# A change to a kernel

A Trainium2 kernel in raw Bass. Each change is traced through the code before it is run; then its result is given, and at the end why.

## The inputs

From the reference program:

~~~python
D_MODEL = 1024
BATCH = 1
SEQ = 512
DEPTH = 1
D_CONV = D_MODEL
CONV_WIDTH = 3
HEAD_DIM = 64
N_HEADS = D_MODEL // HEAD_DIM
N_KV_HEADS = N_HEADS // 8
GROUP = N_HEADS // N_KV_HEADS
WINDOW = 128
BLOCK = 128
N_BUCKETS = 32
MAX_DISTANCE = 128
D_FF = 4 * D_MODEL
EPS = 1e-6
NEG_INF = -1e30
Q_COLS = N_HEADS * HEAD_DIM
KV_COLS = N_KV_HEADS * HEAD_DIM
IN_COLS = 3 * D_CONV + Q_COLS + 2 * KV_COLS + 2 * D_MODEL
SPLITS = (D_CONV, 2 * D_CONV, 3 * D_CONV,
          3 * D_CONV + Q_COLS,
          3 * D_CONV + Q_COLS + KV_COLS,
          3 * D_CONV + Q_COLS + 2 * KV_COLS,
          3 * D_CONV + Q_COLS + 2 * KV_COLS + D_MODEL)
kernel_name = "hybrid_conv_swa_gated_block"
_drawn_inputs = setup_inputs
def setup_inputs(seed: int = 0) -> dict:
    key = jax.random.key(seed)
    ks = jax.random.split(key, 14)
    f32 = jnp.float32
    nrm = lambda k, shape, scale: jax.random.normal(k, shape, f32) * scale
    return {
        "x": nrm(ks[0], (BATCH, SEQ, D_MODEL), 1.0),
        "attn_norm_g": 1.0 + nrm(ks[1], (DEPTH, D_MODEL), 0.05),
        "w_in": nrm(ks[2], (DEPTH, D_MODEL, IN_COLS), D_MODEL ** -0.5),
        "conv_w": nrm(ks[3], (DEPTH, CONV_WIDTH, D_CONV), CONV_WIDTH ** -0.5),
        "w_conv_out": nrm(ks[4], (DEPTH, D_CONV, D_MODEL), D_CONV ** -0.5),
        "attn_sinks": nrm(ks[5], (DEPTH, N_HEADS), 0.5),
        "rel_bias": nrm(ks[6], (N_BUCKETS, N_HEADS), 0.5),
        "w_attn_out": nrm(ks[7], (DEPTH, Q_COLS, D_MODEL), Q_COLS ** -0.5),
        "w_o": nrm(ks[8], (DEPTH, D_MODEL, D_MODEL), D_MODEL ** -0.5),
        "mlp_norm_g": 1.0 + nrm(ks[9], (DEPTH, D_MODEL), 0.05),
        "w_up": nrm(ks[10], (DEPTH, D_MODEL, D_FF), D_MODEL ** -0.5),
        "w_down": nrm(ks[11], (DEPTH, D_FF, D_MODEL), D_FF ** -0.5),
        "final_norm_g": 1.0 + nrm(ks[12], (D_MODEL,), 0.05),
    }
def setup_inputs(seed=0):
    import zlib
    import numpy as np
    out = dict(_drawn_inputs(seed))
    spreads = {}
    factors = {'attn_sinks': 8.0}
    for name, (base, spread) in spreads.items():
        noise = np.random.default_rng([zlib.crc32(name.encode()), seed]).standard_normal(out[name].shape)
        drawn = base * np.exp(spread * noise) if base else spread * noise
        out[name] = __import__('jax').numpy.asarray(drawn.astype(out[name].dtype))
    for name, factor in factors.items():
        out[name] = (out[name] * factor).astype(out[name].dtype)
    return out
~~~

## The kernel

This version passes the check below. Parts that the changes do not touch are left out, as marked.

~~~python
from contextlib import ExitStack
import numpy as np
import concourse.bass as bass
from concourse import mybir
F32 = mybir.dt.float32
F32R = mybir.dt.float32r
ALU = mybir.AluOpType
ACT = mybir.ActivationFunctionType
P = 128
D = 1024
T = 512
KT = D // P
TB = T // P
# ... lines 14 to 27 left out
STAGES = 13
# ... lines 29 to 76 left out
    before = [m for m in range(n) if slots[m] == slots[n]]
# ... lines 78 to 83 left out
    if s > AO:
        return 9 + 3 * (up_no(s) - 4) + k
    return 3 * s - max(s - 1, 0) + k - (1 if seeded(s) else 0)
def copied_no(s, k):
    return 3 * up_no(s) + k
def home_of(s, name):
    if s == GC:
        return {"B11": 6, "B12": 13, "T3": 13, "T2": 2, "B21": 1, "B22": 1, "T4": 3, "T1": 10}[name]
    if name == "T4":
        return 6 if s < WO else 14 if s == WO else (12, 6)[(s - WO) % 2]
    if s == GA and name == "T1":
        return 13
    turn = {"T3": 0, "B12": 0, "B21": 1, "T1": 2}
    if name in turn:
        return (3, 4, 5 if s == AO else 10)[(s + turn[name]) % 3] if s < WO else (9, 10, 11)[(s - 3 + turn[name]) % 3]
    return {"B11": 0, "B22": 1, "T2": 2}[name] if s < WO else {"B11": 7, "B22": 1, "T2": 8}[name]
def frees(engine, half, t):
    return sum(FREES[KINDS[x]][half] == engine for x in range(t + 1))
class Pass:
    def __init__(self, reg, first, end):
        self.reg, self.first, self.end = reg, first, end
def at(f, x, step, it):
    if isinstance(it, int):
        return f(x + step * it)
    v = [f(x + step * i) for i in range(it.first, it.end)]
    slope = v[1] - v[0]
    assert all(b - a == slope for a, b in zip(v, v[1:]))
    return it.reg * slope + (v[0] - slope * it.first)
def keys_of(n):
    return ((1,), P) if isinstance(n, int) and n == 0 else ((0, 1), 0)
def index(it):
    return it if isinstance(it, int) else it.reg
def first_of(it):
    return it if isinstance(it, int) else it.first
def build(nc, x, attn_norm_g, w_in, conv_w, w_conv_out, attn_sinks, rel_bias, w_attn_out, w_o,
          mlp_norm_g, w_up, w_down, final_norm_g, out):
    ctx = ExitStack()
    with ctx:
        base = -(-nc.sbuf_base // 64) * 64
        top = [base]
        def place(name, shape, dt=F32, offset=None):
            size = 4 * int(np.prod(shape[1:]))
            if offset is None:
                offset = top[0]
                top[0] = -(-(offset + size) // 64) * 64
            return nc.alloc_sbuf_tensor_at(name, shape, dt, offset=offset)
        ring_at = top[0]
        raw = [place(f"raw{i}", [P, 1024]) for i in range(4)]
        wgt = [place(f"wgt{i}", [P, 2, 2048], F32R) for i in range(3)]
        h_at = top[0]
        h = place("h", [P, 2, KT, T], F32R)
        gates = place("gates", [P, 2, KT, T], offset=h_at)
        qa_at = top[0]
        qa = place("qa", [P, KT, T])
        y = place("y", [P, KT, T])
        one_at = top[0]
        bias = place("bias", [P, HEADS, 2 * P])
        qs = place("qs", [P, KT, 2, P], F32R)
        khi = place("khi", [P, KV, T], F32R)
        vnat = place("vnat", [P, TB, KV * HD])
        xn = place("xn", [P, TB, D], offset=one_at)
        mixed = place("mixed", [P, KT, T], offset=one_at)
        hid = place("hid", [P, KT, T], offset=one_at)
        res = place("res", [P, TB, D], offset=one_at + 4 * KT * T)
        top[0] = max(top[0], one_at + 4 * 2 * KT * T)
        two_at = top[0]
        klo = place("klo", [P, KV, T], F32R)
        pr = place("pr", [P, 2, 4, 2 * P])
        pt = place("pt", [P, 2, 2, 4 * P], F32R)
        vs = place("vs", [P, 2, KV, 2, HD], F32R)
        pv_low = place("pv_low", [HD, T])
        slot_at = [two_at + 2 * KT * T * i for i in range(3)] + [one_at + 6 * KT * T, two_at + 6 * KT * T]
        s_hi_tile = [place(f"s_hi_tile{i}", [P, 4, 2 * P], F32R, offset=o) for i, o in enumerate(slot_at)]
        s_lo_tile = [place(f"s_lo_tile{i}", [P, 4, 2 * P], F32R, offset=o + 2 * 4 * 4 * P) for i, o in enumerate(slot_at)]
        top[0] = max(top[0], two_at + 4 * 2 * KT * T)
        top[0] = max(top[0], two_at + 4 * 2 * KT * T)
        ta_at = top[0]
        ta = place("ta", [P, 2, T])
        tz_at = top[0]
        tz = place("tz", [P, 2, T + 2])
# ... lines 164 to 169 stand in the diff
        gfin = place("gfin", [P, D], offset=ty_at)
        BUF = 4 * 2048
        ring = [ring_at + BUF * i for i in range(8)]
        one, two = ([o + BUF * i for i in range(4)] for o in (one_at, two_at))
        home_at = [ring[7], ring[3], ring[1], ring[6], one[2], one[3], ring[4],
                   ring[1], qa_at + BUF, qa_at, ring[2], ring[7], ring[6], two[3], qa_at + 2 * BUF]
        high_at = [ring[5], ring[0]]
        home_raw = [place(f"home_raw{i}", [P, 2048], offset=o) for i, o in enumerate(home_at)]
        home_lo = [place(f"home_lo{i}", [P, 2048], F32R, offset=o) for i, o in enumerate(home_at)]
        high = [place(f"high{i}", [P, 2048], F32R, offset=o) for i, o in enumerate(high_at)]
        h2_at = [h_at, h_at + BUF, qa_at + 2 * BUF, qa_at + 3 * BUF, h_at + 2 * BUF, two[3], h_at + 3 * BUF]
        h2_hi = [place(f"h2_hi{i}", [P, 4, 2 * P], F32R, offset=o) for i, o in enumerate(h2_at)]
        h2_lo = [place(f"h2_lo{i}", [P, 4, 2 * P], F32R, offset=o + BUF // 2) for i, o in enumerate(h2_at)]
        h2_sum = [place(f"h2_sum{i}", [P, 4, 2 * P], offset=o + BUF // 2) for i, o in enumerate(h2_at)]
        h2_a11, h2_a12, h2_a21, h2_a22 = (place(n, [P, 4, 2 * P], offset=o) for n, o in (
            ("h2_a11", h2_at[M5]), ("h2_a12", h2_at[M3]), ("h2_a21", h2_at[M7]), ("h2_a22", h2_at[N4] + BUF // 2)))
        hs_at = [qa_at + 2 * BUF, qa_at + 3 * BUF, two[3], two_at + 4 * KV * T + 4 * 8 * 2 * P]
        hs_hi = [place(f"hs_hi{i}", [P, 4, 2 * P], F32R, offset=o) for i, o in enumerate(hs_at)]
        hs_lo = [place(f"hs_lo{i}", [P, 4, 2 * P], F32R, offset=o + BUF // 2) for i, o in enumerate(hs_at)]
        hs_sum = [place(f"hs_sum{i}", [P, 4, 2 * P], offset=two[2] + BUF // 2 if i == 1 else o + BUF // 2)
                  for i, o in enumerate(hs_at)]
        hs_part = place("hs_part", [P, 4, 2 * P], offset=hs_at[0])
        pr_at = two_at + 4 * KV * T
        q_at = {M1: ring[4], N2: ring[5], M6: pr_at, M5: one_at + BUF, M7: one[2], M3: ring[1], N4: pr_at}
        ql_at = {**q_at, M1: ring[0], N2: one_at, M6: ring[0]}
        q_raw = {i: place(f"q_raw{i}", [P, 2048], offset=o) for i, o in q_at.items() if i != N4}
        q_raw[N4] = q_raw[M6]
        q_lo = {i: place(f"q_lo{i}", [P, 2048], F32R, offset=o) for i, o in ql_at.items()}
        q_hi = [place(f"q_hi{i}", [P, 2048], F32R, offset=ring[6 + i]) for i in range(2)]
        g_hi, g_lo = (place(n, [P, 4, 2 * P], F32R, offset=one[3] + o) for n, o in (("g_hi", 0), ("g_lo", BUF // 2)))
        ident = place("ident", [P, P])
        pcol = place("pcol", [P, 5 * KT])
        rbt = place("rbt", [HEADS, BUCKETS])
        rrow_at = top[0]
        prow = place("prow", [5 * KT, P])
        ext = place("ext", [HEADS, 3 * P])
        rrow = place("rrow", [P, T], offset=rrow_at)
        vdif = place("vdif", [P, TB - 1, KV * HD], offset=rrow_at)
        sink = place("sink", [P, HEADS])
        eps = place("eps", [P, 1])
        ssq = place("ssq", [P, TB])
        rms = place("rms", [P, 2, TB])
        ss2 = place("ss2", [P, 3, TB])
        rr2 = place("rr2", [P, 2, TB])
        ss3 = place("ss3", [P, 2, TB])
        rms3 = place("rms3", [P, 3, TB])
        top_m = place("top_m", [P, 2, 4])
        neg_m = place("neg_m", [P, 2, 4])
        snk_d = place("snk_d", [P, 2, 4])
        den = place("den", [P, 2, 4])
        tot = place("tot", [P, 2, 4])
        rec = place("rec", [P, 2, 4])
        g1, g2 = 0, KT
        bias_rows = nc.dram_tensor("bias_rows", (HEADS, 3 * P), F32)
        h_sums = nc.dram_tensor("h_sums", (4, 2, P, 8 * P), F32)
        pair = [ctx.enter_context(nc.psum_tensor(f"pair{i}", [P, 2, T], F32)) for i in range(4)]
        bank = [pair[i // 2][:, i % 2, :] for i in range(8)]
        def region(s, i):
            chain, n2 = ((0, 1), (3, 0), (1, 3), (0, 1))[s] if s < WO else (0, 1) if is_up(s) else (1, 3)
            other = 3 if s == WO else 2
            return {N2: 2 if s == WO else n2, M5: other, M3: other}.get(i, chain)
        B_SC, B_PT, B_PV, B_VT = 2, 4, 6, 3
        B_KV, B_TILE = 2, 2
        Q_REGION = {N2: 0, M5: 2, M3: 2}
        def sem(name):
            return ctx.enter_context(nc.semaphore(name))
        x_in = [sem(f"x_in{b}") for b in range(TB)]
        raw_in = [sem(f"raw_in{i}") for i in range(4)]
        rows_in, table_in, bias_out, bias_in, out_done = (
            sem(n) for n in ("rows_in", "table_in", "bias_out", "bias_in", "out_done"))
        res_in = [sem(f"res_in{i}") for i in range(2)]
        hi_ready, lo_ready = sem("hi_ready"), sem("lo_ready")
        half_ready = [sem(f"half_ready{j}") for j in range(2)]
        free_act = [sem(f"free_act{j}") for j in range(2)]
        free_dve = [sem(f"free_dve{j}") for j in range(2)]
        ident_step, zeroed, ext_step = sem("ident_step"), sem("zeroed"), sem("ext_step")
        par_t, par_ready = sem("par_t"), sem("par_ready")
        sq_done, rms_step, xn_ready, xt_ready = sem("sq_done"), sem("rms_step"), sem("xn_ready"), sem("xt_ready")
        h_hi, h_ready = sem("h_hi"), sem("h_ready")
        wide = sem("wide")
# ... lines 250 to 359 left out
        def _(sp):
# ... lines 361 to 375 left out
            def load_x(b):
                sp.dma_start(xn[:, b, :], x[b * P:(b + 1) * P, :]).then_inc(x_in[b], 16)
# ... lines 378 to 481 left out
        def _(pool):
            g = nc.gpsimd
            g.memset(ident[:, :], 0.0).then_inc(ident_step, 1)
            g.memset(eps[:, :], EPS).then_inc(ident_step, 1)
            pool.wait_ge(ident_step, 2)
            g.affine_select(out=ident[:, :], in_=ident[:, :], compare_op=ALU.not_equal, fill=1.0, base=0,
                            pattern=[[-1, P]], channel_multiplier=1).then_inc(ident_step, 1)
# ... lines 489 to 549 left out
                mask(TB - 1, qd)
            for s in range(GA, STAGES):
                add_t3(s)
                if s == WO:
                    pool.wait_ge(s_lo, part_no(AO, M7) + 1)
                else:
                    wait_used(pool, s - 1, M1 if s == AO else M7)
                t1_first(s)
                t1_second(s)
            def gain(b):
                pool.wait_ge(ss3_ready, b + 1)
                ch = early(b)
                r = res[:, b, 512 * ch:512 * ch + 512]
                g.tensor_tensor(r, r, gfin[:, 512 * ch:512 * ch + 512], ALU.mult).then_inc(gained, 1)
            pool.wait_ge(gfin_in, 16)
            gain(0)
            gain(1)
        N_ZEROED = 1
        @block.tensor
        def _(pe):
            mm = nc.tensor.matmul
            def transposed_strip(s, step, it, t, tstep, rhs, hooks={}):
                first = first_of(it)
                w = wgt[weight_slot(s + step * first)][:, :, :].rearrange("p c (k n) -> p c k n", k=KT)
                quarters = [(j, e) for j in range(2) for e in range(2)]
                for q, (j, e) in enumerate(quarters):
                    if e == 0 and t + tstep * first > 0:
                        who = FREES[KINDS[t - 1 + tstep * first]][j]
                        wait(pe, (free_act if who == "A" else free_dve)[j],
                             at(lambda v: frees(who, j, v), t - 1, tstep, it))
                    if j == 0:
                        wait(pe, lo_ready, at(lambda v: 2 * v + e + 1, s, step, it))
                    for k in range(4 * e, 4 * e + 4):
                        half = cols(j * P, P)
                        wh, wl = w[:, 0, k, half], w[:, 1, k, half]
                        mm(bank[j][:, :], wh, rhs[:, 0, k, :], start=(k == 0), stop=False)
                        mm(bank[j][:, :], wh, rhs[:, 1, k, :], start=False, stop=False)
                        last = mm(bank[j][:, :], wl, rhs[:, 0, k, :], start=False, stop=(k == KT - 1))
                    if e == 1:
                        last.then_inc(half_ready[j], 1)
                    for f in hooks.get(q, ()):
                        f()
            def scores(n, qd):
                if qd == 0:
                    pe.wait_ge(free_dve[1], 1)
                    wait(pe, qs_ready, 2 * n + 2)
                wait(pe, logits, 4 * n + qd)
                kbs, lo = keys_of(n)
                keys = cols((n + kbs[0] - 1) * P, len(kbs) * P)
                for i in range(4):
                    head = 4 * qd + i
                    acc = bank[B_SC + i // 2][:, 256 * (i % 2) + lo:256 * (i % 2) + 256]
                    q = qs[:, head // 2, head % 2, :]
                    kg = head // (HEADS // KV)
                    mm(acc, q, khi[:, kg, keys], start=True, stop=False)
                    last = mm(acc, q, klo[:, kg, keys], start=False, stop=True)
                last.then_inc(qk_ready, 1)
            def transpose_probs(n, qd):
                wait(pe, p_ready, 4 * n + (qd + 1))
                wait(pe, pt_ready, 4 * n + qd)
                for i in range(4):
                    c = 2 * (i % 2) + i // 2
                    last = nc.tensor.transpose(bank[B_PT][:, c * P:(c + 1) * P], pr[:, qd % 2, i, P:2 * P], ident[:, :])
                last.then_inc(t_ready, 1)
            def values(n, qd):
                wait(pe, pt_ready, 4 * n + (qd + 1))
                if qd == 0:
                    wait(pe, vs_ready, n + 1)
                wait(pe, pv_out, 4 * n + qd)
                kg = qd // 2
                steps = [(kb, part) for kb in reversed(keys_of(n)[0]) for part in range(2)]
                for e, (kb, part) in enumerate(steps):
                    if e == 2:
                        wait(pe, pt_masked, 8 * n + (2 * qd - 6))
                    last = mm(bank[B_PV][:, :], vs[:, kb, kg, :, :].rearrange("p a d -> p (a d)"), pt[:, part, kb, :],
                              start=(e == 0), stop=(e == len(steps) - 1))
                last.then_inc(pv_ready, 1)
            def tile_place(k):
                return bank[B_TILE + k % 4][:, 2 * P * (k // 4):2 * P * (k // 4) + 2 * P]
            def x_transposes(b):
# ... lines 630 to 637 stand in the diff
                for _ in range(n):
# ... lines 639 to 647 stand in the diff
                at_ = Q_ORDER.index(i)
                whi, wlo = (t[:, :].rearrange("p (k n) -> p k n", k=4) for t in (q_hi[at_ % 2], q_lo[i]))
                if i in HS:
                    ahi, alo = hs_hi[HS.index(i)][:, :, :], hs_lo[HS.index(i)][:, :, :]
                else:
                    ahi, alo = (four_of(h[:, part, :, :], *{M1: (0, 0), N2: (0, 1), N4: (1, 1)}[i]) for part in range(2))
                acc = four(Q_REGION.get(i, 3))
                for kind in range(3):
                    w, a_ = ((whi, ahi), (whi, alo), (wlo, ahi))[kind]
                    early_ = i in (M1, N2)
                    if early_ and kind < 2:
                        order = [(k, f) for k in range(4) for f in range(4)]
                    elif early_:
                        order = [(k, f) for e in range(2) for f in range(4) for k in (2 * e, 2 * e + 1)]
                    else:
                        by_k = i == M6 and kind == 0
                        order = [(k, f) for k in range(4) for f in range(4)] if by_k else \
                            [(k, f) for f in range(4) for k in range(4)]
                        if kind == 0:
                            pe.wait_ge(q_high, 5 if i == M6 else at_ + 4)
                        elif kind == 2:
                            pe.wait_ge(q_low, at_ + 3)
                        if i in HS:
                            if kind == 0:
                                pe.wait_ge(hs_split, H_HIGHS[i] + 1)
                            elif kind == 1:
                                pe.wait_ge(hs_ready, H_SUMS[i] + 1)
                    seen = 0
                    for k, f in order:
                        if i == M6 and kind == 0 and (k, f) == (2, 0):
                            pe.wait_ge(q_high, 6)
                        if early_ and k + 1 > seen:
                            seen = k + 1
                            if kind == 0:
                                pe.wait_ge(h_hi, 4 * at_ + k + 1)
                                if k % 2 == 0:
                                    pe.wait_ge(q_high, 2 * at_ + k // 2 + 1)
                            elif kind == 1:
                                pe.wait_ge(h_ready, 4 * at_ + k + 1)
                            elif k % 2 == 0:
                                pe.wait_ge(q_low, 2 * at_ + k // 2 + 1)
                        last = mm(acc[:, f, :], w[:, k, f * P:(f + 1) * P], a_[:, k, :],
                                  start=(i in (M1, N2, M5) and kind == 0 and k == 0 and f % 2 == 0),
                                  stop=(kind == 2 and k == 3), skip_group_check=True)
                        if kind == 2 and k == 3 and f % 2 == 1:
                            last.then_inc(q_prod, 1)
                    if kind in between:
                        between[kind]()
            def late_transposes():
                pe.wait_ge(h_ready, 8)
                x_transposes(2)
                x_transposes(3)
            def kv_strip():
                w = wgt[weight_slot(S_KV)][:, :, :].rearrange("p c (k n) -> p c k n", k=KT)
                for j in range(2):
                    if j:
                        pe.wait_ge(wide, 4)
                    for at_, k in enumerate(KV_ORDER):
                        if j == 0:
                            pe.wait_ge(lo_ready, k // 4 + 1)
                            pe.wait_ge(h_ready, 8 + max(LATE_TILES.index(k), 1) + 1)
                        half = cols((1 - j) * P, P)
                        wh, wl = w[:, 0, k, half], w[:, 1, k, half]
                        first, end = at_ == 0, at_ == KT - 1
                        acc = bank[B_KV + j][:, :]
                        mm(acc, wh, h[:, 0, k, :], start=first, stop=False)
                        mm(acc, wh, h[:, 1, k, :], start=False, stop=False)
                        last = mm(acc, wl, h[:, 0, k, :], start=False, stop=end)
                    last.then_inc(half_ready[j], 1)
            q_product(M1)
            q_product(N2, {0: late_transposes})
            kv_strip()
            pe.wait_ge(q_c11_base, 1)
            def value_transposes():
                pe.wait_ge(free_act[0], 1)
                pe.wait_ge(free_dve[1], 1)
                for b in range(TB):
                    last = nc.tensor.transpose(bank[B_VT][:, b * P:(b + 1) * P], ty[:, 1, b * P:(b + 1) * P],
                                               ident[:, :])
                last.then_inc(vt_done, 1)
# ... lines 728 to 757 left out
            def residual_transposes(i, j, r):
                for k in range(4):
                    for b in range(2):
                        last = nc.tensor.transpose(four(r)[:, k, b * P:(b + 1) * P],
                                                   res[:, 2 * i + b, 512 * j + k * P:512 * j + (k + 1) * P], ident[:, :])
                last.then_inc(rt_ready, 1)
            def mixed_transposes(at_, r):
# ... lines 765 to 767 left out
                for k in range(4):
                    for b in range(2):
                        c = P * (k % 2)
                        last = nc.tensor.transpose(four(r)[:, k, b * P:(b + 1) * P],
                                                   four_of(mixed, i, j)[:, 2 * b + k // 2, c:c + P], ident[:, :])
                last.then_inc(mix_t, 1)
            def row_transposes():
                pe.wait_ge(rbc_ready, 1)
                pe.wait_ge(h2_raw, 12)
                for b in range(TB):
                    last = nc.tensor.transpose(bank[7][:, b * P:(b + 1) * P], rbc[:, b, :], ident[:, :])
                last.then_inc(rrow_t, 1)
# ... lines 780 to 784 left out
            def up_product(s, i, fresh, between=None):
# ... lines 786 to 788 left out
                for kind in range(3):
# ... lines 790 to 799 left out
                    for f in range(4):
                        for k in range(4):
                            last = mm(acc[:, f, :], w[:, k, f * P:(f + 1) * P], a_[:, k, :],
                                      start=(fresh and kind == 0 and k == 0 and f % 2 == 0),
                                      stop=(kind == 2 and k == 3), skip_group_check=True)
                        if kind == 2 and f % 2 == 1:
                            last.then_inc(prod, 1)
                    if between and kind == between[0]:
                        between[1]()
            def product(s, i, fresh, between={}):
# ... lines 810 to 819 left out
                for at_, (b, kind) in enumerate(order):
# ... lines 821 to 839 left out
                    for k in range(4):
                        last = mm(pair[region(s, i)][:, b, :], a_[:, k, b * P:(b + 1) * P], w[:, k, :],
                                  start=(fresh and kind == 0 and k == 0), stop=(kind == 2 and k == 3),
                                  skip_group_check=True)
                    if kind == 2:
                        last.then_inc(prod, 1)
# ... lines 846 to 938 left out
        def _(act):
# ... lines 940 to 957 left out
            act.wait_ge(ident_step, 2)
            a(rms[:, 0, 0:1], eps[:, :], ACT.Sqrt)
            def root(b):
                act.wait_ge(x_in[b], 16)
                a(ta[:, :, :].rearrange("p a n -> p (a n)"), xn[:, b, :], ACT.Square,
                  accum_out=ssq[:, b:b + 1]).then_inc(sq_done, 1)
                act.wait_ge(sq_done, b + 1)
                a(rms[:, 0, b:b + 1], ssq[:, b:b + 1], ACT.Sqrt, bias=eps[:, :], scale=1.0 / D).then_inc(root_done, 1)
# ... lines 966 to 1058 left out
            def stage_values(n):
# ... lines 1060 to 1062 left out
                for kb in keys_of(n)[0]:
                    last = a(vs[:, kb, :, 0, :], block_values(n, kb), ACT.Copy)
                last.then_inc(vs_hi, 1)
# ... lines 1066 to 1333 left out
                    a(rr2[:, 0, :], ss2[:, 2, :], ACT.Sqrt, bias=eps[:, :], scale=1.0 / D).then_inc(rr2_step, 1)
                if first:
                    h2_high(M7)
                else:
                    square(s, 0)
                high_part(s, M7)
                copy_out(s, zc12, M6, -1.0)
                if first:
                    act.wait_ge(rrow_t, 1)
                    a(rrow[:, :], bank[7], ACT.Copy).then_inc(rrow_ready, 1)
                    h2_high(M3)
                    h2_high(N4)
                    square(s, 0)
                s_high(s + 1, M1)
                high_part(s, M3)
                copy_out(s, zc22, M5)
                high_part(s, N4)
                square(s, 1)
                high_part(s + 1, M1)
                square(s, 2)
                s_high(s + 1, N2)
                high_part(s + 1, N2)
                square(s, 3)
                high_part(s + 1, M6)
                s_high(s + 1, M6)
                high_part(s + 1, M5)
                s_high(s + 1, M5)
                high_part(s + 1, M7)
                s_high(s + 1, M7)
                high_part(s + 1, M3)
                s_high(s + 1, M3)
                if s + 2 >= STAGES:
                    act.wait_ge(s_lo, part_no(STAGES - 1, M5) + 1)
                    for b in range(2):
                        early_squares(b)
                high_part(s + 1, N4)
                s_high(s + 1, N4)
                if s + 2 < STAGES:
                    high_part(s + 2, M1)
            for b in range(2, TB):
                early_squares(b)
            act.wait_ge(ss3_ready, TB)
            a(rms3[:, 0, :], ss3[:, 0, :], ACT.Identity, bias=eps[:, :], scale=1.0 / D).then_inc(root3_part, 1)
            act.wait_ge(root3_part, 1)
            def root_of(b):
                act.wait_ge(drained, drained_before(STAGES - 1) + 6 + b)
                act.wait_ge(ss3_ready, TB + b)
                sum_squares(b, 1 - early(b), 1)
                act.wait_ge(ss3_ready, TB + b + 1)
                a(rms3[:, 1, b:b + 1], ss3[:, 1, b:b + 1], ACT.Sqrt, bias=rms3[:, 0, b:b + 1],
                  scale=1.0 / D).then_inc(root3_done, 1)
            def scale_early(b):
                if b < 2:
                    act.wait_ge(gained, b + 1)
                else:
                    act.wait_ge(gained_late, b - 1)
                act.wait_ge(fin_step, b + 1)
                ch = early(b)
                a(res[:, b, 512 * ch:512 * ch + 512], res[:, b, 512 * ch:512 * ch + 512], ACT.Copy,
                  scale=rms3[:, 2, b:b + 1]).then_inc(out_early[b], 1)
            root_of(0)
            root_of(1)
            scale_early(0)
            root_of(2)
            scale_early(1)
            root_of(3)
            scale_early(3)
            act.wait_ge(out_early[3], 1)
            act.dma_start(out[rows_of(3), 512:D], res[:, 3, 512:D]).then_inc(out_done, 16)
        @block.vector
        def _(dve):
            v = nc.vector
            def lo_chunks(s, step=0, it=0, chunks=(0, 1)):
                s1 = s + step * first_of(it)
                for e in chunks:
                    wait(dve, hi_ready, at(lambda w: 2 * w + e + 1, s, step, it))
                    w = wgt[weight_slot(s1)]
                    v.tensor_tensor(w[:, 1, 1024 * e:1024 * e + 1024], raw[raw_slot(2 * s1 + e)][:, :],
                                    f32(w[:, 0, 1024 * e:1024 * e + 1024]), ALU.subtract).then_inc(lo_ready, 1)
            def scale_x(b):
# ... lines 1414 to 1420 stand in the diff
                v.tensor_tensor(q_lo[i][:, c], q_raw[i][:, c], f32(q_hi[at_ % 2][:, c]), ALU.subtract).then_inc(q_low, 1)
            def q_low_part(i):
                at_ = Q_ORDER.index(i)
                dve.wait_ge(q_high, at_ + 4)
                if i == M6:
                    dve.wait_ge(q_prod, 2)
                v.tensor_tensor(q_lo[i][:, :], q_raw[i][:, :], f32(q_hi[at_ % 2][:, :]), ALU.subtract).then_inc(q_low, 1)
            def tile_of(k):
                return bank[B_TILE + k % 4][:, 2 * P * (k // 4):2 * P * (k // 4) + 2 * P]
            def tile_high(k):
                dve.wait_ge(xt_ready, k + 1)
                v.tensor_scalar(h[:, 0, k, 0:2 * P], tile_of(k), pcol[:, g1 + k:g1 + k + 1], None, ALU.mult
                                ).then_inc(h_hi, 1)
            def tile_low(half, at_, k):
                if half:
                    dve.wait_ge(h_hi, 8 + 2 * (at_ // 2) + 2)
                    if at_ < 2:
                        dve.wait_ge(wide, 2)
                else:
                    dve.wait_ge(h_hi, at_ + 1)
                t = cols(2 * P * half, 2 * P)
                v.scalar_tensor_tensor(out=h[:, 1, k, t], in0=tile_of(k), scalar=pcol[:, g1 + k:g1 + k + 1],
                                       in1=f32(h[:, 0, k, t]), op0=ALU.mult, op1=ALU.subtract).then_inc(h_ready, 1)
            def late_low(n):
# ... lines 1445 to 1453 stand in the diff
            for k in range(4):
                tile_low(0, k, k)
            q_low_half(M1, 0)
            q_low_half(M1, 1)
            scale_x(2)
            for k in range(4, 8):
                tile_low(0, k, k)
            scale_x(3)
            q_low_half(N2, 0)
            q_low_half(N2, 1)
            late_low(0)
            lo_chunks(S_KV, chunks=(0,))
            late_low(1)
            lo_chunks(S_KV, chunks=(1,))
            late_low(2)
            late_low(3)
            def h_part(part, i, j):
                return f32(four_of(h[:, part, :, :], i, j))
            def step_done(n):
                dve.wait_ge(hs_step, n)
            def h_s3():
                dve.wait_ge(wide, 8)
                v.tensor_tensor(hs_part[:, :, :], h_part(0, 0, 0), four_of(qa, 1, 0), ALU.subtract).then_inc(hs_step, 1)
                step_done(1)
                v.tensor_tensor(hs_sum[0][:, :, :], hs_part[:, :, :], h_part(1, 0, 0), ALU.add).then_inc(hs_step, 1)
            def h_s2():
                step_done(2)
                v.scalar_tensor_tensor(out=hs_sum[1][:, :, :], in0=four_of(qa, 1, 1), scalar=-1.0, in1=hs_sum[0][:, :, :],
                                       op0=ALU.mult, op1=ALU.subtract).then_inc(hs_step, 1)
            def h_s1():
                step_done(3)
                v.tensor_tensor(hs_sum[2][:, :, :], h_part(0, 0, 0), hs_sum[1][:, :, :], ALU.add).then_inc(hs_step, 1)
                step_done(4)
                v.tensor_tensor(hs_sum[2][:, :, :], hs_sum[2][:, :, :], h_part(1, 0, 0), ALU.add).then_inc(hs_step, 1)
            def h_s4():
                step_done(3)
                v.tensor_tensor(hs_sum[3][:, :, :], h_part(0, 0, 1), hs_sum[1][:, :, :], ALU.add).then_inc(hs_step, 1)
                step_done(6)
                v.tensor_tensor(hs_sum[3][:, :, :], hs_sum[3][:, :, :], h_part(1, 0, 1), ALU.add).then_inc(hs_step, 1)
            def sum_low(i):
                dve.wait_ge(hs_split, H_HIGHS[i] + 1)
                k = HS.index(i)
                v.tensor_tensor(hs_lo[k][:, :, :], hs_sum[k][:, :, :], f32(hs_hi[k][:, :, :]), ALU.subtract
                                ).then_inc(hs_ready, 1)
            def q_sum_t2():
                dve.wait_ge(q_t3_in, 16)
                for e in range(2):
                    c = cols(1024 * e, 1024)
                    v.tensor_tensor(q_raw[M6][:, c], q_raw[M1][:, c], q_raw[M7][:, c], ALU.add).then_inc(q_t2, 1)
            def q_add(i, j, of, base, done, op):
                dve.wait_ge(base, 1)
                dve.wait_ge(q_prod, 2 * Q_ORDER.index(of) + 2)
                c = four_of(qa, i, j)
                v.tensor_tensor(c, c, four(Q_REGION.get(of, 3)), op).then_inc(done, 1)
            h_s3()
            h_s2()
            q_sum_t2()
            sum_low(M6)
            h_s1()
            q_low_part(M6)
            sum_low(M5)
            q_add(0, 0, N2, q_c11_base, q_c11, ALU.add)
            q_low_part(M5)
            sum_low(M7)
            q_low_part(M7)
            h_s4()
            for kg in range(KV):
                src = slice(HD * kg, HD * kg + HD)
                dve.wait_ge(k_hi, 2 * kg + 2)
                for up in range(2):
                    i = v.scalar_tensor_tensor(out=klo[HD * up:HD * up + HD, kg, :], in0=bank[B_KV + 1][src, :],
                                               scalar=SCALE, in1=f32(khi[src, kg, :]), op0=ALU.mult,
                                               op1=ALU.subtract)
            i.then_inc(free_dve[1], 1)
            sum_low(M3)
            q_low_part(M3)
            q_add(1, 1, M7, q_c22_base, q_c22, ALU.subtract)
            dve.wait_ge(vt_done, 1)
            v.tensor_copy(vnat[:, :, :], bank[B_VT][:, :].rearrange("p (b n) -> p b n", b=TB)).then_inc(v_ready, 1)
            q_low_part(N4)
# ... lines 1534 to 1546 left out
            def add_bias(n, qd):
# ... lines 1548 to 1558 left out
                v.tensor_scalar(neg_m[:, qd % 2, :], top_m[:, qd % 2, :], -1.0, None, ALU.mult)
# ... lines 1560 to 1564 left out
            def normalise(n, qd):
# ... lines 1566 to 1571 left out
                for i in range(4):
                    w = pr[:, s, i, P:2 * P]
                    i_ = v.tensor_scalar(w, w, rec[:, s, i:i + 1], None, ALU.mult)
# ... lines 1575 to 1585 left out
            def conv(n, it, j):
                dve.wait_ge(half_ready[j], at(lambda w: w + 1, S_MIX + 1, 3, it))
                dve.wait_ge(free_act[j], at(lambda w: frees("A", j, w), S_MIX, 3, it))
                v.tensor_tensor(tz[:, j, 2:T + 2], bank[j][:, :], ta[:, j, :], ALU.mult).then_inc(free_dve[j], 1)
# ... lines 1590 to 1592 left out
                v.tensor_scalar(ty[:, j, :], tz[:, j, 2:T + 2], tap(2), None, ALU.mult).then_inc(conv1, 1)
                for i in (1, 0):
                    dve.wait_ge(conv1, n * 6 + (3 * j + 2 - i))
                    v.scalar_tensor_tensor(out=ty[:, j, :], in0=tz[:, j, i:T + i], scalar=tap(i), in1=ty[:, j, :],
                                           op0=ALU.mult, op1=ALU.add).then_inc(conv1, 1)
            def conv_gate(n, it, j):
                dve.wait_ge(half_ready[j], at(lambda w: w + 1, S_MIX + 2, 3, it))
                wait(dve, conv1, n * 6 + (3 * j + 3))
                v.tensor_tensor(y[:, cols(n * 2 + j, 1), :], bank[j][:, :].rearrange("p (a n) -> p a n", a=1),
                                ty[:, j:j + 1, :], ALU.mult).then_inc(free_dve[j], 1)
# ... lines 1603 to 1694 left out
            def s2(s):
# ... lines 1696 to 1700 left out
                v.scalar_tensor_tensor(out=sum_of(s, 2)[:, :, :], in0=a_part(s, 1, 1), scalar=-1.0, in1=a_part(s, 1, 0),
                                       op0=ALU.mult, op1=ALU.subtract).then_inc(sums(s), 1)
# ... lines 1703 to 1733 left out
            def h2_s3_s2():
# ... lines 1735 to 1737 left out
                v.scalar_tensor_tensor(out=h2_sum[M6][:, :, :], in0=h2_a22[:, :, :], scalar=-1.0, in1=h2_sum[M7][:, :, :],
                                       op0=ALU.mult, op1=ALU.subtract).then_inc(h2_sums, 1)
# ... lines 1740 to 1773 left out
            def gate_conv(at_):
# ... lines 1775 to 1777 left out
                v.tensor_tensor(u, u, src[:, :, :], ALU.mult).then_inc(gated, 1)
            def gate_attn(at_):
# ... lines 1780 to 1782 left out
                v.tensor_tensor(u, u, src[:, :, :], ALU.mult).then_inc(weighed, 1)
# ... lines 1784 to 1788 left out
            def relu(s, at_):
# ... lines 1790 to 1796 left out
                v.scalar_tensor_tensor(out=z[:, :, :], in0=src[:, :, :], scalar=0.0, in1=factors, op0=ALU.max,
                                       op1=ALU.mult).then_inc(relu_done, 1)
# ... lines 1799 to 1936 left out
            def gain(b):
# ... lines 1938 to 1940 left out
                v.tensor_tensor(r, r, gfin[:, 512 * ch:512 * ch + 512], ALU.mult).then_inc(gained_late, 1)
            def scale_late(b):
# ... lines 1943 to 1945 left out
                v.scalar_tensor_tensor(out=r, in0=r, scalar=rms3[:, 2, b:b + 1], in1=gfin[:, 512 * ch:512 * ch + 512],
                                       op0=ALU.mult, op1=ALU.mult).then_inc(out_late, 1)
            for s in range(WO + 1, STAGES, 2):
                last = s + 2 > STAGES - 1
# ... lines 1950 to 1979 left out
                if last:
                    drain(s + 1, 1, 0, 0, N2, ALU.add)
                more = 1 if last else 0
# ... lines 1983 to 1992 left out
                if last:
# ... lines 1994 to 1996 left out
                if last:
# ... lines 1998 to 2015 left out
            v.tensor_scalar(res[:, 2, 512:D], res[:, 2, 512:D], rms3[:, 2, 2:3], None, ALU.mult).then_inc(out_early[2], 1)
# ... lines 2017 to 2035 left out
~~~

## The check

Each version is built for the chip and then run in the instruction-level simulator with its race detector on. The run must end, and the outputs must be finite and agree with the reference within bounds. A version can fail by a data race, a semaphore race, a deadlock, NaN or inf, wrong values, a read of memory that it has not written, or a refusal by the build. The simulator fills memory that was never written with NaN and refuses most reads of bytes that still belong to an earlier tile.

## Change 1, to the kernel above

~~~diff
--- before.py
+++ after.py
@@ -164,6 +164,7 @@
         ty_at = top[0]
         ty = place("ty", [P, 2, T])
         rbc = place("rbc", [P, TB, P], offset=ty_at + 4 * T)
+        diag = place("diag", [P, TB, P], offset=ty_at)
         zc11, zc12, zc22 = (place(n, [P, 4, 2 * P], offset=o) for n, o in
                             (("zc11", ta_at), ("zc12", tz_at), ("zc22", ty_at)))
         m2_sum, m1_sum = (place(n, [P, 4, 2 * P], offset=o) for n, o in (("m2_sum", ta_at), ("m1_sum", tz_at)))
@@ -630,8 +631,8 @@
                 pe.wait_ge(xn_ready, b + 1)
                 for n in range(4):
                     for k in (n, n + 4):
-                        last = nc.tensor.transpose(tile_place(k)[:, P * (b % 2):P * (b % 2) + P],
-                                                   xn[:, b, k * P:(k + 1) * P], ident[:, :])
+                        last = mm(tile_place(k)[:, P * (b % 2):P * (b % 2) + P], xn[:, b, k * P:(k + 1) * P],
+                                  diag[:, b, :], start=True, stop=True)
                     if b % 2:
                         last.then_inc(xt_ready, 1)
             def idle_transposes(n):
@@ -639,9 +640,9 @@
                     nc.tensor.transpose(bank[KT - 2][:, 3 * P:T], ident[:, :], ident[:, :])
             pe.wait_ge(ident_step, 3)
             idle_transposes(28)
-            x_transposes(0)
             pe.wait_ge(rows_in, 16 * 3)
             nc.tensor.transpose(bank[KT - 1][:, T - 5 * KT:T], prow[:, :], ident[0:5 * KT, 0:5 * KT]).then_inc(par_t, 1)
+            x_transposes(0)
             x_transposes(1)
             idle_transposes(4)
             def q_product(i, between={}):
@@ -1414,7 +1415,7 @@
                 dve.wait_ge(root_done, b + 1)
                 v.reciprocal(rms[:, 1, b:b + 1], rms[:, 0, b:b + 1]).then_inc(rms_step, 1)
                 dve.wait_ge(rms_step, b + 1)
-                v.tensor_scalar(xn[:, b, :], xn[:, b, :], rms[:, 1, b:b + 1], None, ALU.mult).then_inc(xn_ready, 1)
+                v.tensor_scalar(diag[:, b, :], ident[:, :], rms[:, 1, b:b + 1], None, ALU.mult).then_inc(xn_ready, 1)
             def q_low_half(i, e):
                 at_, c = Q_ORDER.index(i), cols(1024 * e, 1024)
                 dve.wait_ge(q_high, 2 * at_ + e + 1)
@@ -1445,9 +1446,9 @@
                 for at_ in (2 * n, 2 * n + 1):
                     tile_low(1, at_, LATE_TILES[at_])
             scale_x(0)
-            scale_x(1)
             dve.wait_ge(par_t, 1)
             v.tensor_copy(pcol[:, :], bank[KT - 1][:, T - 5 * KT:T]).then_inc(par_ready, 1)
+            scale_x(1)
             dve.wait_ge(par_ready, 1)
             for k in range(4):
                 tile_high(k)
~~~

### Trace

1. The diff, hunk by hunk.
 - `diag`, [P, TB, P] F32, is placed at `ty_at`.
 - `x_transposes`: the transpose of `xn` against `ident` becomes a matmul with stationary `xn` and moving `diag[:, b, :]`, into `tile_place(k)`; `xt_ready` is kept.
 - The PE's `x_transposes(0)` moves behind the `rows_in` wait and the `prow` transpose (`par_t`).
 - `scale_x` writes `diag[:, b, :]` from `ident` instead of scaling `xn` in place; `xn_ready` is kept.
 - The DVE's `scale_x(1)` moves behind the `par_t` wait and the `pcol` copy.

2. Space of `diag`: 4 * 128 * 4 = 2048 bytes, exactly `ty[:, 0, :]`. `rbc` begins at `ty_at + 4 * T` = +2048, so the two do not meet, and `ty[:, 1, :]`, source of the value transposes, is clear as well. The top does not grow. `zc22` and `gfin` overlay it.

3. Does a later user of `ty[:, 0, :]` overtake the last reading of `diag`? The last readings are `x_transposes(2)` and `(3)`, inside `q_product(N2)`. `conv` writes `ty[:, j, :]` only after `half_ready[j]`, raised by PE matmuls issued later, and the Trainium skill's page on TensorE says matmuls complete in program order. The printed writers come after the readers.

4. Arithmetic and PSUM. `lhsT.T @ rhs` gives out[c, t] = sum over u of xn[u, c] * diag[u, t] = xn[t, c] * rms[t], the same tile as before. For k = 0, b = 0 it is bank 2 columns 0:128; k = 4 is bank 2 columns 256:384; k = 7, b = 1 is bank 5 columns 384:512. Each matmul has `start=True, stop=True`, so nothing accumulates; the skill's PSUM page says a first matmul clears bits over the bank, not data, so earlier columns survive. The products M1 and N2 use pairs 3 and 0 (banks 6, 7, 0, 1), not banks 2 to 5. Operands are F32 in SBUF, 128 by 128: legal.

5. `xn` is now left raw. The PE reads it after `xn_ready` b + 1, which follows `root_done`, which follows `x_in[b]`; its bytes have landed. `q_lo[N2]` at `one_at` covers xn blocks 0 and 1, and the DVE writes it after `tile_high` has waited for all eight `xt_ready`, raised by b = 1. That stays ordered.

6. Do the moves make a cycle? PE: `ident_step` 3, `rows_in` 48, prow transpose, then `xn_ready` 1. DVE: `scale_x(0)` needs `root_done` 1, then `par_t` 1, the copy, `scale_x(1)`. The `par_t` increment needs nothing of the DVE. No cycle. The `prow` transpose writes bank 7 columns 472:512, and the 28 idle ones write bank 6; the copy waits on `par_t`.

7. New reader of `ident`: the DVE. Its writers are on Pool: `g.memset(ident...)` raises the semaphore toward 2 along with `eps`, then `pool.wait_ge(ident_step, 2)`, then `affine_select` rewrites `ident` in place and raises it to 3. What makes the DVE's first reading, `scale_x(0)`, follow the third write? Its waits are `root_done` 1 and `rms_step` 1; the second is the DVE's own. No DVE instruction stands before it: after `v = nc.vector` come only definitions, and `scale_x(0)` is the first call.

8. Could `root_done` carry that order? ACT does `act.wait_ge(ident_step, 2)`, the warm-up Sqrt, then in `root(0)` waits for `x_in[0]` 16 and `sq_done` 1. The value 2 is reached by the two memsets, before `affine_select` is even issued. So the chain covers the memset to zero and not the diagonal fill. `x_in[0]` is raised by a load of `x`, unrelated to Pool. ACT lines around the calls of `root` are left out, and no printed wait there gives 3.

9. For b = 1 the question closes: the DVE now waits `par_t` 1 first, and the PE raised it after `ident_step` 3, so b = 1, 2, 3 follow the fill. Block 0 alone lacks it. In the older code only the PE, with its own wait for 3, read `ident` this early; that is the wait the new reader does not inherit.

10. Consequence. In time the load of `x` and the square may well let `affine_select` finish first, so the values could come out right. Yet the DVE's reading of `ident` and Pool's writing of the same SBUF bytes have no semaphore path between them, on every schedule, and the race detector looks for exactly that. The remaining places (space, PSUM, cycles, `xn`) closed. The forecast is a data race on `ident` at `scale_x(0)`, with only an unprinted wait able to undo it.

Verdict before the run: it fails with a data race (chance of passing: 13 in 100).

### Result

The version failed with a data race.

~~~text
RaceCondition: Single-core race (core 0)
READ(ident_181) without proper synchronization with prior op WRITE(ident_181) which is Pool instruction #8, but this READ is only synchronized with Pool instructions through #6.
Prior Instruction I-412 :  PL TensorScalarAffineSelect out=[dt.float32@ident_181_set:[[128, 128], [1, 128]]] in=[R[Pool_val_1065353216_413], dt.float32@ident_181_set:[[128, 128], [1, 128]]] base=0 pattern=[[-1, 128]] channel_multiplier=1 compare_op=AluOpType.not_equal fill_value=nan  update:S[ident_step]++1
Current Instruction I-6340 : DVE TensorScalarPtr wait:S[rms_step]>=1 out=[dt.float32@diag_87_set:[[512, 128], [1, 128]]] in=[dt.float32@ident_181_set:[[128, 128], [1, 128]], dt.float32@rms_191_set+4:[[8, 128], [1, 1]]] op0=AluOpType.mult reverse0=False op1=AluOpType.bypass reverse1=False apply_transpose=False is_tensor_scalar_addr=False is_scalar_tensor_tensor=False is_tensor_tensor_scan=False negate_second_output=False  update:S[xn_ready]++1
~~~

## Why change 1 failed

Another version passed the same check. Against the failing version:

~~~diff
--- before.py
+++ after.py
@@ -1445,6 +1445,7 @@
             def late_low(n):
                 for at_ in (2 * n, 2 * n + 1):
                     tile_low(1, at_, LATE_TILES[at_])
+            dve.wait_ge(ident_step, 3)
             scale_x(0)
             dve.wait_ge(par_t, 1)
             v.tensor_copy(pcol[:, :], bank[KT - 1][:, T - 5 * KT:T]).then_inc(par_ready, 1)
~~~

The change gives the DVE a new early operand: `scale_x(0)` now computes `diag[:, 0, :]` from `ident[:, :]`. Pool builds `ident` in two writes, a memset and then `affine_select`, whose increment brings `ident_step` to 3. Before that first read, inside `scale_x(0)`, the DVE waits only for `root_done` and its own `rms_step`. `root_done` comes from ACT, whose printed wait is `act.wait_ge(ident_step, 2)`; that covers the two memsets and not the fill. The message names this pair: the DVE `TensorScalarPtr` I-6340, writing `diag` and waiting on `rms_step` >= 1, against `TensorScalarAffineSelect` I-412, Pool instruction #8, with the read synchronized only through #6.

In the passing kernel `scale_x` scaled `xn` by `rms` and did not touch `ident`; the transposes that read it stood behind `pe.wait_ge(ident_step, 3)`.

The repair's `dve.wait_ge(ident_step, 3)` before `scale_x(0)` waits for the increment attached to `affine_select` itself, so it is a cure. The rule comes from the skill overview: engines run in parallel, synchronize only through semaphores, and unsynced access to one memory is a real hazard. A chip is exposed too: a read before the fill would find zeros on the diagonal and lose block 0 of the scaled `x`. Whether the timing there ever lets it happen is not run.

The trace in hindsight. Step 7 decided it, by asking which wait puts the DVE's first reading of `ident` after the third increment; step 8 followed the `root_done` chain to `ident_step` 2, and the message agrees. Step 9's limit to block 0 fits I-6340, whose wait is `rms_step` >= 1.

Step 5 miscounts: `x_transposes(1)` raises `xt_ready` once for each of four values of `n`, so four times and not eight, and the DVE's `tile_high` runs for `k` in `range(4)` and waits for at most 4. Its conclusion stands, because the fourth increment sits on the last matmul of b = 1, and the PE completes matmuls in order.

Step 8 left open unprinted ACT lines around the calls of `root`; the result shows that none of them supplied the missing order. Step 3 rested on printed writers only, with lines left out. The repaired version, which keeps the `diag` overlay, the matmuls and the moved `x_transposes(0)`, passed, so in the simulator the conclusions of steps 2 to 6 hold.

To carry over. When a change makes an engine read a constant that another engine builds in several steps, check that this engine's own chain of waits reaches the last building write; a chain through a third engine may cover only an earlier one.
